# A change to a kernel

A Trainium2 kernel in raw Bass. Each change is traced through the code before it is run; then its result is given, and at the end why.

## The inputs

From the reference program:

~~~python
D_MODEL = 1024
BATCH = 1
SEQ = 256
DEPTH = 2
N_MIXERS = 3
GRID_W = 64
Q_BLOCK = 128
EPS = 1e-6
D_FF = 2816
FFN_RES = 0.5
DIFF_HEAD_DIM = 64
DIFF_HEADS = D_MODEL // (2 * DIFF_HEAD_DIM)
ROPE_THETA = 500000.0
ROPE_DIMS = DIFF_HEAD_DIM // 4
NA_HEAD_DIM = 64
NA_HEADS = D_MODEL // NA_HEAD_DIM
NA_WIN_H = 8
NA_WIN_W = 16
GQA_HEAD_DIM = 64
GQA_Q_HEADS = D_MODEL // GQA_HEAD_DIM
GQA_KV_HEADS = GQA_Q_HEADS // 4
AXIAL_THETA = 10000.0
N_A = len(range(0, DEPTH, N_MIXERS))
N_B = len(range(1, DEPTH, N_MIXERS))
N_C = len(range(2, DEPTH, N_MIXERS))
DEPTH_2 = 1
HEAD_DIM = 64
N_MOBA_HEADS = 8
N_FOX_HEADS = 8
MOBA_WIDTH = N_MOBA_HEADS * HEAD_DIM
FOX_WIDTH = N_FOX_HEADS * HEAD_DIM
MOBA_BLOCK = 256
MOBA_TOPK = 3
Q_CHUNK = 128
ROPE_DIM = HEAD_DIM // 4
D_FF_2 = 11 * D_MODEL // 4
CONV_WIDTH = 3
NORM_EPS = 1e-6
N_BRANCH = 2
NEG_INF = -1e30
IN_SPLITS = (MOBA_WIDTH, MOBA_WIDTH, MOBA_WIDTH, FOX_WIDTH, FOX_WIDTH, FOX_WIDTH, N_FOX_HEADS, N_BRANCH * D_MODEL)
def setup_inputs(seed=0):
    out = dict(first_inputs(seed))
    for name, value in second_inputs(seed + 1).items():
        if name != "x":
            out[name + "_2"] = value
    return out
def setup_inputs(seed=0):
    import zlib
    import numpy as np
    out = dict(_drawn_inputs(seed))
    spreads = {}
    factors = {'attn_norm_g_2': 8.0,
     'b_forget_2': 8.0,
     'b_gate_2': 5.538,
     'moba_q_norm_g_2': 8.0,
     'moba_k_norm_g_2': 8.0,
     'fox_q_norm_g_2': 8.0,
     'fox_k_norm_g_2': 8.0,
     'ffn_norm_g_2': 6.829,
     'ffn_conv_b_2': 8.0}
    for name, (base, spread) in spreads.items():
        noise = np.random.default_rng([zlib.crc32(name.encode()), seed]).standard_normal(out[name].shape)
        drawn = base * np.exp(spread * noise) if base else spread * noise
        out[name] = __import__('jax').numpy.asarray(drawn.astype(out[name].dtype))
    for name, factor in factors.items():
        out[name] = (out[name] * factor).astype(out[name].dtype)
    return out
~~~

## The kernel

This version passes the check below. Parts that the changes do not touch are left out, as marked.

~~~python
from contextlib import ExitStack
import concourse.bass as bass
from concourse import mybir
F32 = mybir.dt.float32
F32R = mybir.dt.float32r
ALU = mybir.AluOpType
ACT = mybir.ActivationFunctionType
AX_X = mybir.AxisListType.X
P = 128
S = 256
NT = S // P
D = 1024
KT = D // P
F = 2816
FC = 256
NCH = F // FC
FT = F // P
RING = 6
DMA2 = 32
UP = KT // 2
EPS = 1e-6
# ... lines 22 to 29 left out
B_ATTN, B_FFN, B_SUB, B_CONV, B_END = 0, 8, 16, 17, 17 + 4 * 22
def build(nc, x, norm_g, ffn1_wg, ffn1_wu, ffn1_wd, ffn2_wg, ffn2_wu, ffn2_wd, diff_w_in, diff_w_out,
# ... lines 32 to 36 left out
    with ctx:
        def sb(name, shape, dt=F32):
            return ctx.enter_context(nc.sbuf_tensor(name, shape, dt))
        def sem(name):
            return ctx.enter_context(nc.semaphore(name))
        raw = sb("raw", [P, RING, 2, 512])
        whi = sb("whi", [P, RING, 2, 512], F32R)
        wlo = sb("wlo", [P, RING, 2, 512], F32R)
# ... lines 45 to 47 left out
        thi = sb("thi", [P, 2, S], F32R)
        tlo = sb("tlo", [P, 2, S], F32R)
        qkv = sb("qkv", [P, NT, 3 * D])
        qT = sb("qT", [P, KT, S])
        kT = sb("kT", [P, KT, S])
        osb = sb("osb", [P, NT, D])
        kT1 = osb[:].rearrange("p t (k s) -> p (t k) s", s=S)
        sqa = sb("sqa", [P, D])
        aux = sb("aux", [P, 8192])
        gpost = sb("gpost", [P, D])
# ... lines 58 to 62 left out
        o_sb = qkv[:, :, 0:D]
# ... lines 64 to 67 left out
        lamp = sb("lamp", [P, 2, HD])
        lam = sb("lam", [P, 8])
# ... lines 70 to 76 stand in the diff
        nmx = sb("nmx", [P, 2, 2])
        rs = sb("rs", [P, NT, 16])
# ... lines 79 to 99 left out
        silu = qkv[:, 0, 0:512].rearrange("p (t c) -> p t c", t=NT)
        hs = qkv[:, 0, 512:1024].rearrange("p (t c) -> p t c", t=NT)
        ug = qkv[:, 0, 1024:2048].rearrange("p (t c) -> p t c", t=NT)
        cv0 = qkv[:, 1, 0:512].rearrange("p (f c) -> p f c", f=2)
        cv1 = qkv[:, 1, 512:1024].rearrange("p (f c) -> p f c", f=2)
        cv2 = qkv[:, 1, 1024:1536].rearrange("p (f c) -> p f c", f=2)
        cv3 = qkv[:, 1, 1536:2048].rearrange("p (f c) -> p f c", f=2)
        nab = aux[:, :].rearrange("p (t h c) -> p t h c", t=NT, h=NAH)
        gates = aux[:, 0:4096].rearrange("p (t c) -> p t c", t=NT)
# ... lines 109 to 112 left out
        ps = ctx.enter_context(nc.psum_tensor("ps", [P, 8, 512], F32))
        Y, Z = 0, 4
        scratch = nc.dram_tensor("rpb_scratch", (240, 127), F32, kind="Internal").ap()
        s_dma = [sem(f"unit_landed{i}") for i in range(RING)]
        s_hi = sem("hi_done")
        s_lo = sem("lo_done")
        s_used = sem("unit_used")
        s_cst = sem("ident_landed")
# ... lines 121 to 128 stand in the diff
        s_gev = sem("gains_ready")
        s_gp = sem("post_gain_landed")
        s_src = sem("xt_source_ready")
        s_tr = sem("xt_transposed")
        s_xh = sem("xt_hi")
        s_xl = sem("xt_lo")
        s_ssx = sem("pre_norm_sum")
        s_rx = sem("pre_norm_rstd")
        s_si = sem("silu_done")
        s_hc = sem("hidden_ready")
        s_ht = sem("hidden_transposed")
        s_hth = sem("hidden_hi")
        s_htl = sem("hidden_lo")
        s_ssy = sem("post_norm_sum")
        s_ry = sem("post_norm_rstd")
# ... lines 144 to 152 left out
        s_mx = sem("max_done")
# ... lines 154 to 189 left out
        s_ug = sem("up_copied")
# ... lines 191 to 193 left out
        s_cc = sem("conv_hidden")
        s_t1 = sem("conv_tap1_half")
        s_si2 = sem("conv_silu")
        s_out = sem("out_written")
        block = ctx.enter_context(nc.Block())
        def bank(b, t=0, w=2):
            return ps[:, b:b + w, :].rearrange("p b c -> p (b c)")
        def used(n0):
            return RING + n0 + 1
        def slot(n0):
            return n0 % RING
        def load(sp, n0, it, dsts_srcs):
            s = slot(n0)
            sp.wait_ge(s_lo, n0 + 1 + RING * it)
            for dst, src in dsts_srcs(raw[:, s]):
                sp.dma_start(dst, src).then_inc(s_dma[s], 16)
        def hi(act, n0, it=0):
            if isinstance(it, int) and n0 + RING * it >= N_UNITS:
                return
            s = slot(n0)
            act.wait_ge(s_dma[s], DMA2 * (n0 // RING + 1) + DMA2 * it)
            act.wait_ge(s_used, n0 + 1 + RING * it)
            nc.scalar.copy(whi[:, s], raw[:, s]).then_inc(s_hi, 1)
        def lo(dve, n0, it=0):
            if isinstance(it, int) and n0 + RING * it >= N_UNITS:
                return
            s = slot(n0)
            dve.wait_ge(s_hi, n0 + 1 + RING * it)
            nc.vector.tensor_tensor(wlo[:, s], raw[:, s], whi[:, s].bitcast(F32), ALU.subtract).then_inc(s_lo, 1)
        def mm3(outs, ahi, alo, s, i, start, stop):
            last = None
            for t in range(NT):
                c = slice(t * P, (t + 1) * P)
                nc.tensor.matmul(outs[t], ahi[:, c], whi[:, s, i], start=start, stop=False)
                nc.tensor.matmul(outs[t], ahi[:, c], wlo[:, s, i], start=False, stop=False)
                last = nc.tensor.matmul(outs[t], alo[:, c], whi[:, s, i], start=False, stop=stop)
# ... lines 230 to 236 stand in the diff
                k = 2 * j + i
                last = mm3([ps[:, b] for b in banks], xhi[:, k], xlo[:, k], s, i, k == 0, k == KT - 1)
            last.then_inc(s_used, 1)
            return last
        def row_unit(pe, n0, it, ahi, alo, base, start, stop):
            s = slot(n0)
            pe.wait_ge(s_lo, RING + n0 + 1 + RING * it)
# ... lines 244 to 276 stand in the diff
                    ins = nc.scalar.copy(xhi[:, 2 * b:2 * b + 2, :].rearrange("p k c -> p (k c)"), ps[:, Z + b])
                else:
                    for i in range(2):
# ... lines 280 to 285 stand in the diff
                if gain is None:
                    ins = nc.vector.tensor_tensor(xlo[:, 2 * b:2 * b + 2, :].rearrange("p k c -> p (k c)"), ps[:, Z + b],
                                                  xhi[:, 2 * b:2 * b + 2, :].rearrange("p k c -> p (k c)").bitcast(F32),
                                                  ALU.subtract)
                else:
                    for i in range(2):
                        ins = nc.vector.scalar_tensor_tensor(
# ... lines 293 to 299 stand in the diff
        def gainB(c0):
            return lambda k: gB[:, c0 + k:c0 + k + 1]
        def gain_sub(k):
            return gB[:, B_SUB:B_SUB + 1]
        def pre_act(act, r):
            for t in range(NT):
                nc.scalar.activation(sqa[:], h[:, t], ACT.Square, accum_out=ssx[:, t:t + 1]).then_inc(s_ssx, 1)
                act.wait_ge(s_ssx, 2 * r + t + 1)
        class Steps:
            def __init__(self, eng, s):
                self.eng, self.s, self.n = eng, s, 0
            def done(self, ins):
                ins.then_inc(self.s, 1)
                self.n += 1
                self.eng.wait_ge(self.s, self.n)
        def rstd(steps, out_, ss, n, factor=1.0):
            g = 1.0 / (factor * factor)
            w = out_.shape[-1]
            steps.done(nc.gpsimd.tensor_scalar(out_, ss, g / n, EPS * g, ALU.mult, ALU.add))
            return nc.gpsimd.tensor_tensor(out_, out_, nh[:, 0:w], ALU.pow)
# ... lines 320 to 333 stand in the diff
            pool.wait_ge(s_kz, 2 * m + 1)
            nc.gpsimd.memset(kT1[0:HD], 0.0).then_inc(s_kz, 1)
# ... lines 336 to 351 stand in the diff
            with eng.Fori(0, NCH - 1 if more else NCH - 2) as it:
                body(it)
# ... lines 354 to 364 left out
        def ffn_sp(sp, n0, wg, wu, wd, gain=None):
            for j in range(UP):
                gu_unit(sp, n0 + j, 0, j, 0, wg, wu)
            with sp.Fori(0, NCH - 1) as it:
                for j in range(UP):
                    gu_unit(sp, n0 + 4 + j, it, j, it + 1, wg, wu)
                for j in range(2):
                    down_unit(sp, n0 + 8 + j, it, wd, it * FC + j * P)
            if gain is not None:
# ... lines 374 to 385 stand in the diff
                pe.wait_ge(s_hc, 2 * b + 2 * c + 2)
                for j in range(2):
                    for t in range(NT):
# ... lines 389 to 452 stand in the diff
                for j in range(UP):
                    load(sp, n0 + UP * c + j, 0, lambda dst: [
                        (dst[:, i], w[(2 * j + i) * P:(2 * j + i + 1) * P, c0:c0 + 512]) for i in range(2)])
# ... lines 456 to 467 stand in the diff
        def tops_dve(dve, n0):
            for j in range(UP):
                lo(dve, n0 + RING + j)
        def evac_act(act, m, n0, e, r, order):
# ... lines 472 to 484 stand in the diff
            for j in range(plain):
                pe.wait_ge(s_xl, 4 * r + (first + j) // 2 + 1)
                row_unit(pe, n0 + j, 0, xhi[:, first + j], xlo[:, first + j], base, j == 0, j == kts - 1)
            if early:
                pe.wait_ge(s_xl, 4 * r + (first + kts - 1) // 2 + 1)
# ... lines 490 to 516 left out
        def qT_act(act, m):
            for bk in range(4):
                act.wait_ge(s_qt, 8 * m + bk + 1)
                nc.scalar.activation(qT[:, 2 * bk:2 * bk + 2, :].rearrange("p k c -> p (k c)"), ps[:, Y + bk],
                                     ACT.Copy, scale=HD ** -0.5).then_inc(s_qta, 1)
        def kT_act(act, m):
            for bk in range(4):
                act.wait_ge(s_qt, 8 * m + 4 + bk + 1)
                nc.scalar.copy(kT1[HD:P, 2 * bk:2 * bk + 2, :].rearrange("p k c -> p (k c)"),
                               ps[HD:P, Y + bk]).then_inc(s_kta, 1)
        def kT_dve(dve, m):
            for bk in range(4):
                dve.wait_ge(s_qt, 8 * m + 4 + bk + 1)
                nc.vector.tensor_copy(kT[0:HD, 2 * bk:2 * bk + 2, :].rearrange("p k c -> p (k c)"),
                                      ps[0:HD, Y + bk]).then_inc(s_ktv, 1)
        def attn_pe(pe, m, kind):
# ... lines 533 to 537 left out
            if kind == "b2":
                pe.wait_ge(s_idr, 2)
# ... lines 540 to 546 stand in the diff
                    o = ps[:, Z + i % 2, c * S:c * S + w]
                    fox = kind == "b2" and p >= 4
                    ins = nc.tensor.matmul(o, qT[:, p, t * P:(t + 1) * P], (kT, kT1)[c][:, p, 0:w], start=True, stop=not fox)
                    if fox:
                        pe.wait_ge(s_fr, 1)
                        ins = nc.tensor.matmul(o, cL[:, t * P:(t + 1) * P], cR[:, 2 * (p - 4) + c, 0:w], start=False, stop=True)
                    if kind == "b2":
                        ins = nc.tensor.matmul(ps[:, Z + i % 2, c * S + t * P:c * S + (t + 1) * P], identr, causr,
                                               start=False, stop=True, skip_group_check=True)
                ins.then_inc(s_sc, 1)
            def turn(i):
                p, t = TASKS[i]
                if i == 0:
                    pe.wait_ge(s_qa, 6 * m + 6)
                    pe.wait_ge(s_qv, 6 * m + 6)
                if kind == "diff":
                    pe.wait_ge(s_a, b + i + 1)
                else:
                    pe.wait_ge(s_ex, 2 * (b + i + 1))
                if i >= 2:
                    pe.wait_ge(s_ate, b + i - 1)
                for c in range(1 if kind == "diff" else 2):
                    for st in range(keys(kind, t)):
                        ins = nc.tensor.transpose(ps[:, Z + 2 + i % 2, (2 * c + st) * P:(2 * c + st + 1) * P],
                                                  ex[:, i % NEX, c, st * P:(st + 1) * P], ident)
                ins.then_inc(s_at, 1)
# ... lines 573 to 623 left out
        def attn_dve(dve, steps, m, kind):
            b = NTASK * m
            def head_sums(t):
# ... lines 627 to 629 left out
                for _ in range(2):
                    ins = nc.vector.tensor_tensor(sso[:, t, 0:8], sso[:, t, 0:8], ri[:, t, 0:8], ALU.mult)
                    if _ == 0:
                        steps.done(ins)
                ins.then_inc(s_ss, 1)
# ... lines 635 to 638 left out
            def normal(t):
                dve.wait_ge(s_pv, b + 8 * (t + 1))
                dve.wait_ge(s_ex, 2 * (b + 8 * (t + 1)))
# ... lines 642 to 651 stand in the diff
                    w = keys(kind, t) * P
                    dve.wait_ge(s_sc, b + i + 1)
                    sc = ps[:, Z + i % 2].rearrange("p (c k) -> p c k", c=2)[:, :, 0:w]
# ... lines 655 to 661 left out
                    nc.vector.tensor_reduce(nmx[:, i % 2], sc, AX_X, ALU.max, negate=True).then_inc(s_mx, 1)
                if i >= 1 and kind == "diff":
# ... lines 664 to 669 left out
                    nc.vector.scalar_tensor_tensor(out=ex[:, j % NEX, 0], in0=ex[:, j % NEX, 1], scalar=wgt[:, 1:2],
                                                   in1=ex[:, j % NEX, 0], op0=ALU.mult, op1=ALU.add).then_inc(s_a, 1)
# ... lines 672 to 682 left out
        def rope_dve(dve, steps, c0, groups):
            tmp = [qT[:, 0:4, :].rearrange("p k c -> p (k c)")[:, 0:groups * 16].rearrange("p (g c) -> p g c", c=16),
                   qT[:, 4:8, :].rearrange("p k c -> p (k c)")[:, 0:groups * 16].rearrange("p (g c) -> p g c", c=16)]
            for t in range(NT):
# ... lines 687 to 692 left out
                steps.done(nc.vector.tensor_tensor(tmp[1][:, :, 8:16], v[:, :, 0:8], psin, ALU.mult))
                last = nc.vector.tensor_tensor(v[:, :, 0:16], tmp[0], tmp[1], ALU.add)
                if t == 0:
# ... lines 696 to 708 stand in the diff
                    for j in range(2):
                        for t in range(NT):
# ... lines 711 to 734 stand in the diff
                for j in range(2):
                    nc.scalar.activation(cv0[:, j], ps[:, Z + 3, j * S:(j + 1) * S], ACT.Identity,
# ... lines 737 to 757 stand in the diff
            taps = gB[:, B_CONV:B_END].rearrange("p (k f) -> p k f", k=TAPS + 1)
            def conv(c):
# ... lines 760 to 762 left out
                for j in range(2):
                    nc.vector.scalar_tensor_tensor(out=cv0[:, j, 1:S], in0=ps[:, Z + 3, j * S:(j + 1) * S - 1],
                                                   scalar=cw[:, 1, j:j + 1], in1=cv0[:, j, 1:S],
                                                   op0=ALU.mult, op1=ALU.add).then_inc(s_t1, 1)
                for j in range(2):
                    dve.wait_ge(s_t1, 2 * c + 1 + j)
                    ins = nc.vector.scalar_tensor_tensor(out=cv0[:, j, 2:S], in0=ps[:, Z + 3, j * S:(j + 1) * S - 2],
                                                         scalar=cw[:, 0, j:j + 1], in1=cv0[:, j, 2:S],
                                                         op0=ALU.mult, op1=ALU.add)
# ... lines 772 to 786 stand in the diff
        at = 0
        for name, count in (("f0", 66), ("qkv0", 24), ("out0", 8), ("f1", 66), ("f2", 66), ("qkv1", 24), ("out1", 8),
# ... lines 789 to 791 left out
        ends = {1: 66, 2: 98, 3: 164, 4: 230, 5: 262, 6: 328, 7: 384, 8: 450}
        N_UNITS = ends.get(stage, 450)
# ... lines 794 to 801 stand in the diff
            i, j = POST[q]
            sp.dma_start(gpost[:], norm_g[i, j:j + 1, :].broadcast_to([P, D])).then_inc(s_gp, 16)
        @block.sync
        def _(sp):
# ... lines 806 to 812 stand in the diff
                post_gain(sp, 1)
                row_sp(sp, n["out0"], diff_w_out[0], D)
# ... lines 815 to 824 left out
            if stage >= 7:
# ... lines 826 to 828 left out
                row_sp(sp, n["bra"], w_branch_moba_2[0], 512)
                row_sp(sp, n["out2"], w_out_2[0], D)
# ... lines 831 to 840 stand in the diff
            pool.dma_start(rowsB[B_ATTN:B_ATTN + 8], attn_norm_g_2.rearrange("a (k c) -> (a k) c", c=P)).then_inc(s_rowsB, 16)
            pool.dma_start(rowsB[B_FFN:B_FFN + 8], ffn_norm_g_2.rearrange("a (k c) -> (a k) c", c=P)).then_inc(s_rowsB, 16)
# ... lines 843 to 846 left out
            nc.gpsimd.memset(nh[:], -0.5).then_inc(s_nh, 1)
# ... lines 848 to 895 left out
            if stage >= 7:
                pool.dma_start(bgate, b_gate_2.rearrange("a b c -> a (b c)").broadcast_to([P, 2 * D])).then_inc(s_aux2, 16)
# ... lines 898 to 905 left out
                for t in range(NT):
                    pool.wait_ge(s_ss, 2 + 2 * (t + 1))
                    rstd(steps, ro[:, t], sso[:, t], HD).then_inc(s_ro, 1)
# ... lines 909 to 911 left out
        def _(act):
# ... lines 913 to 931 stand in the diff
                    evac_act(act, m, n0, e, r, IN_ORDER)
# ... lines 933 to 935 left out
                tops_act(act, n0 + UP * 5)
# ... lines 937 to 943 stand in the diff
                qkv_act(0, n["qkv0"], 1)
                attn_act(act, 0, "diff")
                act.wait_ge(s_sub, 1)
# ... lines 947 to 980 stand in the diff
                for e in range(4):
                    tops_act(act, n0 + UP * e)
# ... lines 983 to 985 left out
                for k in range(4):
                    if k == 3:
                        act.wait_ge(s_ss, 3)
                    nc.scalar.activation(sq4[k], qkv[:, k // 2, (k % 2) * 1536:(k % 2) * 1536 + D],
                                         ACT.Square).then_inc(s_sq, 1)
# ... lines 991 to 995 left out
                nc.scalar.activation(lf[:, 1], lf[:, 1], ACT.Exp, scale=-1.0).then_inc(s_fe, 1)
# ... lines 997 to 1000 left out
                nc.scalar.copy(cH, ps[:, Y, 0:S]).then_inc(s_fh, 1)
# ... lines 1002 to 1007 left out
                xt_act(act, 9, None)
                act.wait_ge(s_g, 8)
# ... lines 1010 to 1022 stand in the diff
        def _(dve):
# ... lines 1024 to 1031 stand in the diff
            dve.wait_ge(s_cst2, 16)
            dve.wait_ge(s_rx, 1)
# ... lines 1034 to 1092 left out
            if stage >= 7:
# ... lines 1094 to 1151 left out
                nc.vector.tensor_tensor(cB[96:128], cH[96:128].bitcast(F32), ps[96:128, Y, 0:S], ALU.subtract).then_inc(s_fcv, 1)
# ... lines 1153 to 1160 left out
                nc.vector.tensor_tensor(cR[:], cB.unsqueeze(1).broadcast_to([P, 8, S]),
                                        head_row.unsqueeze(2).broadcast_to([P, 8, S]), ALU.mult).then_inc(s_fr, 1)
# ... lines 1163 to 1166 left out
                dve.wait_ge(s_used, used(n["brb"] + 3))
                dve.wait_ge(s_sg, 2)
                for t in range(NT):
# ... lines 1170 to 1182 stand in the diff
                    lo(dve, n["out2"] + RING + j)
                add_dve(dve, 8, n["out2"] + 7)
# ... lines 1185 to 1189 left out
        def _(pe):
            pe.sem_inc(s_used, RING)
# ... lines 1192 to 1198 stand in the diff
            ffn_pe(pe, 0, n["f0"], 0)
            def qkv_pe(m, n0, r, kind):
# ... lines 1201 to 1325 left out
~~~

## The check

Each version is built for the chip and then run in the instruction-level simulator with its race detector on. The run must end, and the outputs must be finite and agree with the reference within bounds. A version can fail by a data race, a semaphore race, a deadlock, NaN or inf, wrong values, a read of memory that it has not written, or a refusal by the build. The simulator fills memory that was never written with NaN and refuses most reads of bytes that still belong to an earlier tile. The race detector takes semaphore waits and drains, with what follows from them, as order. Queue order serves between TensorE's matmuls and transposes, except in the row-tile case below; on another engine it does not order a compute instruction's write after an earlier compute instruction's read, whatever the distance. It also counts as data races, when nothing orders them, two engines on one PSUM bank and 32-partition quadrant, reads included; two matmuls from different row tiles of one tiling mode into one bank and quadrant; and two Pool instructions in which different Q7 cores both read or both write the same 16 partitions, the cores being counted from each operand's start partition. A wait on an engine's compute instruction covers its earlier compute instructions. Most reads of SBUF or PSUM bytes last written under another tensor's name are refused, padding included.

## Change 1, to the kernel above

~~~diff
--- before.py
+++ after.py
@@ -70,7 +70,7 @@
         nh = sb("nh", [P, 32])
         ssx = sb("ssx", [P, NT])
         rx = sb("rx", [P, NT])
-        ssy = sb("ssy", [P, NT])
+        ssy = sb("ssy", [P, NT, 2])
         ry = sb("ry", [P, NT])
         sso = sb("sso", [P, NT, 32])
         ro = sb("ro", [P, NT, 32])
@@ -121,8 +121,8 @@
         s_cst2 = sem("consts_landed")
         s_rowsB = sem("rowsB_landed")
         s_idr = sem("f32r_consts_ready")
-        s_yt = sem("first_y_tile_done")
-        s_x = sem("x_landed")
+        s_yt = sem("y_bank_done")
+        s_x = [sem(f"x_landed{t}") for t in range(NT)]
         s_rows = sem("rows_landed")
         s_nh = sem("half_exponent_set")
         s_gT = sem("gains_transposed")
@@ -230,7 +230,7 @@
             return last
         def col_unit(pe, n0, it, j, banks, r=None):
             if r is not None:
-                pe.wait_ge(s_xl, 4 * r + max(j + 1, 2))
+                pe.wait_ge(s_xl, 4 * r + j + 1)
             s = slot(n0)
             pe.wait_ge(s_lo, RING + n0 + 1 + RING * it)
             for i in range(2):
@@ -244,33 +244,42 @@
             for i in range(2):
                 last = mm3([ps[:, base + i], ps[:, base + 2 + i]], ahi, alo, s, i, start, stop)
             last.then_inc(s_used, 1)
-        def last_rows(pe, n0, acts, base):
+        def last_rows(pe, n0, acts, base, ready=None):
             for u in range(2):
                 pe.wait_ge(s_lo, RING + n0 + u + 1)
-            for t in range(NT):
+            for idx in range(4):
+                t, i = idx // 2, idx % 2
                 c = slice(t * P, (t + 1) * P)
                 for u in range(2):
                     ahi, alo = acts[u]
-                    for i in range(2):
-                        o, w = ps[:, base + 2 * t + i], slot(n0 + u)
-                        nc.tensor.matmul(o, ahi[:, c], whi[:, w, i], start=False, stop=False)
-                        nc.tensor.matmul(o, ahi[:, c], wlo[:, w, i], start=False, stop=False)
-                        last = nc.tensor.matmul(o, alo[:, c], whi[:, w, i], start=False, stop=u == 1)
-                    if t == NT - 1:
+                    if idx == 0 and u == 1 and ready is not None:
+                        pe.wait_ge(*ready)
+                    o, w = ps[:, base + idx], slot(n0 + u)
+                    nc.tensor.matmul(o, ahi[:, c], whi[:, w, i], start=False, stop=False)
+                    nc.tensor.matmul(o, ahi[:, c], wlo[:, w, i], start=False, stop=False)
+                    last = nc.tensor.matmul(o, alo[:, c], whi[:, w, i], start=False, stop=u == 1)
+                    if idx == 3:
                         last.then_inc(s_used, 1)
                     elif u == 1:
                         last.then_inc(s_yt, 1)
+        def y_bank(eng, yt, last, idx):
+            if idx < 3:
+                eng.wait_ge(s_yt, 3 * (yt - 1) + idx + 1)
+            else:
+                eng.wait_ge(s_used, used(last))
         def xt_pe(pe, r, src, reverse=False):
             for t in range(NT):
-                if r:
-                    pe.wait_ge(s_src, 2 * (r - 1) + t + 1)
+                if r == 0:
+                    pe.wait_ge(s_x[t], 16)
                 for k in range(KT):
+                    if r and k % 4 == 0:
+                        pe.wait_ge(s_src, 4 * (r - 1) + 2 * t + k // 4 + 1)
                     o = ps[:, Z + k // 2, (k % 2) * S + t * P:(k % 2) * S + (t + 1) * P]
                     a = src[:, t, k * P:(k + 1) * P]
                     ins = nc.tensor.matmul(o, a, flip, start=True, stop=True) if reverse else nc.tensor.transpose(o, a, ident)
                     if t == NT - 1 and k % 2 == 1:
                         ins.then_inc(s_tr, 1)
-        def xt_act(act, r, gain):
+        def xt_act(act, r, gain, late=None):
             for b in range(4):
                 act.wait_ge(s_tr, 4 * r + b + 1)
                 if gain is None:
@@ -280,6 +289,8 @@
                         ins = nc.scalar.activation(xhi[:, 2 * b + i], ps[:, Z + b, i * S:(i + 1) * S], ACT.Copy,
                                                    scale=gain(2 * b + i))
                 ins.then_inc(s_xh, 1)
+                if b == 1 and late is not None:
+                    hi(act, late)
         def xt_dve(dve, r, gain, late=None):
             for b in range(4):
                 dve.wait_ge(s_xh, 4 * r + b + 1)
@@ -293,7 +304,7 @@
                             out=xlo[:, 2 * b + i], in0=ps[:, Z + b, i * S:(i + 1) * S], scalar=gain(2 * b + i),
                             in1=xhi[:, 2 * b + i].bitcast(F32), op0=ALU.mult, op1=ALU.subtract)
                 ins.then_inc(s_xl, 1)
-                if b == 0 and late is not None:
+                if b == 1 and late is not None:
                     lo(dve, late)
         def gainA(layer, j):
             return lambda k: gA[:, (layer * 6 + j) * KT + k:(layer * 6 + j) * KT + k + 1]
@@ -320,14 +331,15 @@
         def pre_pool(pool, steps, r):
             pool.wait_ge(s_ssx, 2 * r + 2)
             rstd(steps, rx[:], ssx[:], D).then_inc(s_rx, 1)
-        def post_act(act, q, yt, last):
-            act.wait_ge(s_yt, yt)
-            for t in range(NT):
-                if t:
-                    act.wait_ge(s_used, used(last))
-                    act.wait_ge(s_ssy, 2 * q + t)
-                nc.scalar.activation(sqa[:], bank(Y + 2 * t), ACT.Square, accum_out=ssy[:, t:t + 1]).then_inc(s_ssy, 1)
-                hi(act, last - 1 + t + RING)
+        def post_act(act, q, yt, last, factor):
+            for idx in range(4):
+                t, i = idx // 2, idx % 2
+                y_bank(act, yt, last, idx)
+                if idx >= 2:
+                    act.wait_ge(s_ssy, 4 * q + idx - 1)
+                nc.scalar.activation(sqa[:, i * 512:(i + 1) * 512], ps[:, Y + idx], ACT.Square,
+                                     scale=D ** -0.5 / factor, accum_out=ssy[:, t, i:i + 1]).then_inc(s_ssy, 1)
+            hi(act, last - 1 + RING)
         def zero_pool(pool, m, r):
             pool.wait_ge(s_rx, r + 1)
             nc.gpsimd.memset(kT[HD:P], 0.0).then_inc(s_kz, 1)
@@ -336,16 +348,21 @@
             pool.wait_ge(s_kz, 2 * m + 2)
         def post_pool(pool, steps, q, factor):
             for t in range(NT):
-                pool.wait_ge(s_ssy, 2 * q + t + 1)
-                rstd(steps, ry[:, t:t + 1], ssy[:, t:t + 1], D, factor).then_inc(s_ry, 1)
+                pool.wait_ge(s_ssy, 4 * q + 2 * t + 2)
+                steps.done(nc.gpsimd.tensor_scalar(ry[:, t:t + 1], ssy[:, t, 0:1], ssy[:, t, 1:2], EPS / (factor * factor),
+                                                   ALU.add, ALU.add))
+                nc.gpsimd.tensor_tensor(ry[:, t:t + 1], ry[:, t:t + 1], nh[:, 0:1], ALU.pow).then_inc(s_ry, 1)
         def post_dve(dve, steps, q, last):
             dve.wait_ge(s_gp, 16 * (q + 1))
             for t in range(NT):
-                dve.wait_ge(s_ssy, 2 * q + t + 1)
-                steps.done(nc.vector.tensor_tensor(osb[:, t], bank(Y + 2 * t), gpost[:], ALU.mult))
+                cols = [slice(0, 512), slice(512, 1024)]
+                for i in range(2):
+                    dve.wait_ge(s_ssy, 4 * q + 2 * t + i + 1)
+                    steps.done(nc.vector.tensor_tensor(osb[:, t, cols[i]], ps[:, Y + 2 * t + i], gpost[:, cols[i]], ALU.mult))
                 dve.wait_ge(s_ry, 2 * q + t + 1)
-                nc.vector.scalar_tensor_tensor(out=h[:, t], in0=osb[:, t], scalar=ry[:, t:t + 1], in1=h[:, t],
-                                               op0=ALU.mult, op1=ALU.add).then_inc(s_src, 1)
+                for i in range(2):
+                    nc.vector.scalar_tensor_tensor(out=h[:, t, cols[i]], in0=osb[:, t, cols[i]], scalar=ry[:, t:t + 1],
+                                                   in1=h[:, t, cols[i]], op0=ALU.mult, op1=ALU.add).then_inc(s_src, 1)
             lo(dve, last - 1 + RING)
         def chunks(eng, n0, body):
             more = n0 + 66 < N_UNITS
@@ -374,12 +391,30 @@
                 post_gain(sp, gain)
             for j in range(2):
                 down_unit(sp, n0 + 64 + j, 0, wd, (NCH - 1) * FC + j * P)
-        def gate_up(pe, n0, it, r=None):
-            for j in range(UP):
-                col_unit(pe, n0 + j, it, j, [Z, Z + 1], r)
-        def down(pe, n0, it, start, stop):
-            for j in range(2):
-                row_unit(pe, n0 + j, it, thi[:, j], tlo[:, j], Y, start and j == 0, stop and j == 1)
+        def gate_up(pe, n0, it, units=range(UP), r=None, base=Z):
+            for j in units:
+                col_unit(pe, n0 + j, it, j, [base, base + 1], r)
+        def ffn_pe_with(pe, f, n0, r, turn):
+            b = 2 * NCH * f
+            gate_up(pe, n0, 0, r=r, base=Y + 2)
+            gate_up(pe, n0 + 4, 0, range(2))
+            turn(0)
+            gate_up(pe, n0 + 4, 0, range(2, UP))
+            def body(it, start):
+                pe.wait_ge(s_htl, b + 2 * it + 2)
+                row_unit(pe, n0 + 8, it, thi[:, 0], tlo[:, 0], Y, start, False)
+                turn(it + 1)
+                row_unit(pe, n0 + 9, it, thi[:, 1], tlo[:, 1], Y, False, False)
+            body(0, True)
+            with pe.Fori(1, NCH - 1) as it:
+                gate_up(pe, n0 + 4, it)
+                body(it, False)
+            pe.wait_ge(s_htl, b + 2 * NCH - 1)
+            last_rows(pe, n0 + 64, [(thi[:, j], tlo[:, j]) for j in range(2)], Y, (s_htl, b + 2 * NCH))
+        def rows_used(eng, n0, c, j):
+            if isinstance(c, int) and c == 0:
+                return
+            eng.wait_ge(s_used, used(n0 + 8 + j) - RING + RING * c)
         def ffn_pe(pe, f, n0, r):
             b = NCH * f
             def hidden_t(c):
@@ -389,64 +424,59 @@
                         ins = nc.tensor.transpose(ps[:, Z + 2, j * S + t * P:j * S + (t + 1) * P],
                                                   hs[:, t, j * P:(j + 1) * P], ident)
                 ins.then_inc(s_ht, 1)
-            gate_up(pe, n0, 0, r)
-            hidden_t(0)
-            def body(it, start):
-                gate_up(pe, n0 + 4, it)
-                pe.wait_ge(s_htl, b + it + 1)
-                down(pe, n0 + 8, it, start, False)
-                hidden_t(it + 1)
-            body(0, True)
-            with pe.Fori(1, NCH - 1) as it:
-                body(it, False)
-            pe.wait_ge(s_htl, b + NCH)
-            last_rows(pe, n0 + 64, [(thi[:, j], tlo[:, j]) for j in range(2)], Y)
+            ffn_pe_with(pe, f, n0, r, hidden_t)
         def ffn_act(act, f, n0, r):
             b = NCH * f
-            def swish(last):
+            def swish(last, base=Z):
                 act.wait_ge(s_used, used(last))
                 for t in range(NT):
-                    nc.scalar.activation(silu[:, t], ps[:, Z + t, 0:FC], ACT.Silu, scale=rx[:, t:t + 1]).then_inc(s_si, 1)
-            def hidden(c):
-                act.wait_ge(s_ht, b + c + 1)
-                nc.scalar.copy(thi[:, :, :].rearrange("p f c -> p (f c)"), ps[:, Z + 2]).then_inc(s_hth, 1)
+                    nc.scalar.activation(silu[:, t], ps[:, base + t, 0:FC], ACT.Silu, scale=rx[:, t:t + 1]).then_inc(s_si, 1)
+            def hidden(c, j):
+                if j == 0:
+                    act.wait_ge(s_ht, b + c + 1)
+                rows_used(act, n0, c, j)
+                nc.scalar.copy(thi[:, j], ps[:, Z + 2, j * S:(j + 1) * S]).then_inc(s_hth, 1)
             for j in range(3):
                 hi(act, n0 + RING + j)
             act.wait_ge(s_rx, r + 1)
-            swish(n0 + 3)
+            swish(n0 + 3, Y + 2)
             hi(act, n0 + RING + 3)
-            hidden(0)
+            hidden(0, 0)
+            hidden(0, 1)
             def body(it):
                 for j in range(3):
                     hi(act, n0 + RING + 4 + j, it)
                 swish(n0 + 7 + RING * it)
-                for j in range(3, 6):
-                    hi(act, n0 + RING + 4 + j, it)
-                hidden(it + 1)
+                hi(act, n0 + RING + 7, it)
+                for j in range(2):
+                    hidden(it + 1, j)
+                    hi(act, n0 + RING + 8 + j, it)
             chunks(act, n0, body)
         def ffn_dve(dve, f, n0):
             b = NCH * f
-            def gated(c):
+            def gated(c, base=Z):
                 for t in range(NT):
                     dve.wait_ge(s_si, 2 * b + 2 * c + t + 1)
-                    nc.vector.scalar_tensor_tensor(out=hs[:, t], in0=ps[:, Z + t, FC:2 * FC], scalar=rx[:, t:t + 1],
+                    nc.vector.scalar_tensor_tensor(out=hs[:, t], in0=ps[:, base + t, FC:2 * FC], scalar=rx[:, t:t + 1],
                                                    in1=silu[:, t], op0=ALU.mult, op1=ALU.mult).then_inc(s_hc, 1)
-            def hidden(c):
-                dve.wait_ge(s_hth, b + c + 1)
-                nc.vector.tensor_tensor(tlo[:, :, :].rearrange("p f c -> p (f c)"), ps[:, Z + 2],
-                                        thi[:, :, :].rearrange("p f c -> p (f c)").bitcast(F32), ALU.subtract).then_inc(s_htl, 1)
+            def hidden(c, j):
+                dve.wait_ge(s_hth, 2 * b + 2 * c + j + 1)
+                nc.vector.tensor_tensor(tlo[:, j], ps[:, Z + 2, j * S:(j + 1) * S], thi[:, j].bitcast(F32),
+                                        ALU.subtract).then_inc(s_htl, 1)
             for j in range(3):
                 lo(dve, n0 + RING + j)
-            gated(0)
+            gated(0, Y + 2)
             lo(dve, n0 + RING + 3)
-            hidden(0)
+            hidden(0, 0)
+            hidden(0, 1)
             def body(it):
                 for j in range(3):
                     lo(dve, n0 + RING + 4 + j, it)
                 gated(it + 1)
-                for j in range(3, 6):
-                    lo(dve, n0 + RING + 4 + j, it)
-                hidden(it + 1)
+                lo(dve, n0 + RING + 7, it)
+                for j in range(2):
+                    hidden(it + 1, j)
+                    lo(dve, n0 + RING + 8 + j, it)
             chunks(dve, n0, body)
         def chunk_sp(sp, n0, w, cols):
             for c, c0 in enumerate(cols):
@@ -456,12 +486,14 @@
         def row_sp(sp, n0, w, rows):
             for j in range(rows // P):
                 down_unit(sp, n0 + j, 0, w, j * P)
+        def chunk_bank(e):
+            return Y + 2 if e == 0 else Z + 2 * (e % 2)
         def chunk_pe(pe, m, n0, e, units, r=None):
             if e >= 2:
                 pe.wait_ge(s_qa, 6 * m + e - 1)
                 pe.wait_ge(s_qv, 6 * m + e - 1)
             for j in units:
-                col_unit(pe, n0 + UP * e + j, 0, j, [Z + 2 * (e % 2), Z + 2 * (e % 2) + 1], r)
+                col_unit(pe, n0 + UP * e + j, 0, j, [chunk_bank(e), chunk_bank(e) + 1], r)
         def tops_act(act, n0):
             for j in range(UP):
                 hi(act, n0 + RING + j)
@@ -472,13 +504,13 @@
             act.wait_ge(s_used, used(n0 + UP * e + 3))
             if e == 0:
                 act.wait_ge(s_rx, r + 1)
-            nc.scalar.activation(qkv[:, 0, order[e] * 512:(order[e] + 1) * 512], ps[:, Z + 2 * (e % 2)], ACT.Copy,
+            nc.scalar.activation(qkv[:, 0, order[e] * 512:(order[e] + 1) * 512], ps[:, chunk_bank(e)], ACT.Copy,
                                  scale=rx[:, 0:1]).then_inc(s_qa, 1)
         def evac_dve(dve, m, n0, e, r, order):
             dve.wait_ge(s_used, used(n0 + UP * e + 3))
             if e == 0:
                 dve.wait_ge(s_rx, r + 1)
-            nc.vector.tensor_scalar(qkv[:, 1, order[e] * 512:(order[e] + 1) * 512], ps[:, Z + 2 * (e % 2) + 1],
+            nc.vector.tensor_scalar(qkv[:, 1, order[e] * 512:(order[e] + 1) * 512], ps[:, chunk_bank(e) + 1],
                                     rx[:, 1:2], None, ALU.mult).then_inc(s_qv, 1)
         def proj_pe(pe, n0, r, kts, base, first=0, early=True):
             plain = kts - 2 if early else kts
@@ -540,7 +572,9 @@
                 pe.wait_ge(s_g, 8)
             def scores(i):
                 p, t = TASKS[i]
-                if i >= 2:
+                if i >= 2 and kind == "na":
+                    pe.wait_ge(s_mx, b + i - 1)
+                elif i >= 2:
                     pe.wait_ge(s_ex, 2 * (b + i - 1))
                 w = keys(kind, t) * P
                 for c in range(2):
@@ -642,10 +676,12 @@
                 steps.done(nc.vector.reciprocal(ri[:, t], rs[:, t]))
                 scaled(t, ri[:, t], 16)
             def scaled(t, by, groups):
-                nc.vector.tensor_tensor(o_sb[:, t].rearrange("p (g c) -> p g c", g=groups),
-                                        bank(Y + 2 * t).rearrange("p (g c) -> p g c", g=groups),
-                                        by.unsqueeze(2).broadcast_to([P, groups, D // groups]),
-                                        ALU.mult).then_inc(s_src, 1)
+                g = groups // 2
+                for i in range(2):
+                    nc.vector.tensor_tensor(o_sb[:, t, i * 512:(i + 1) * 512].rearrange("p (g c) -> p g c", g=g),
+                                            ps[:, Y + 2 * t + i].rearrange("p (g c) -> p g c", g=g),
+                                            by[:, i * g:(i + 1) * g].unsqueeze(2).broadcast_to([P, g, 512 // g]),
+                                            ALU.mult).then_inc(s_src, 1)
             for i in range(NTASK + 1):
                 if i < NTASK:
                     p, t = TASKS[i]
@@ -696,13 +732,12 @@
                     steps.done(last)
             last.then_inc(s_qr, 1)
         def add_dve(dve, yt, last):
-            dve.wait_ge(s_yt, yt)
-            for t in range(NT):
-                if t:
-                    dve.wait_ge(s_used, used(last))
-                nc.vector.tensor_tensor(h[:, t], h[:, t], bank(Y + 2 * t), ALU.add).then_inc(s_src, 1)
+            for idx in range(4):
+                c = slice((idx % 2) * 512, (idx % 2 + 1) * 512)
+                y_bank(dve, yt, last, idx)
+                nc.vector.tensor_tensor(h[:, idx // 2, c], h[:, idx // 2, c], ps[:, Y + idx], ALU.add).then_inc(s_src, 1)
         def conv_ffn_pe(pe):
-            b, n0 = NCH * 4, n["f4"]
+            n0 = n["f4"]
             def turn(c):
                 pe.wait_ge(s_ug, 2 * c + 2)
                 for g in range(2):
@@ -711,24 +746,13 @@
                             ins = nc.tensor.transpose(ps[:, Z + 2 + g, j * S + t * P:j * S + (t + 1) * P],
                                                       ug[:, t, g * FC + j * P:g * FC + (j + 1) * P], ident)
                 ins.then_inc(s_ut, 1)
-            gate_up(pe, n0, 0, 11)
-            turn(0)
-            def body(it, start):
-                gate_up(pe, n0 + 4, it)
-                pe.wait_ge(s_htl, b + it + 1)
-                down(pe, n0 + 8, it, start, False)
-                turn(it + 1)
-            body(0, True)
-            with pe.Fori(1, NCH - 1) as it:
-                body(it, False)
-            pe.wait_ge(s_htl, b + NCH)
-            last_rows(pe, n0 + 64, [(thi[:, j], tlo[:, j]) for j in range(2)], Y)
+            ffn_pe_with(pe, 4, n0, 11, turn)
         def conv_ffn_act(act):
-            b, n0 = NCH * 4, n["f4"]
-            def copy_up(last):
+            n0 = n["f4"]
+            def copy_up(last, base=Z):
                 act.wait_ge(s_used, used(last))
                 for t in range(NT):
-                    nc.scalar.activation(ug[:, t], ps[:, Z + t], ACT.Copy, scale=rx[:, t:t + 1]).then_inc(s_ug, 1)
+                    nc.scalar.activation(ug[:, t], ps[:, base + t], ACT.Copy, scale=rx[:, t:t + 1]).then_inc(s_ug, 1)
             def conv(c):
                 act.wait_ge(s_ut, c + 1)
                 act.wait_ge(s_cw, c + 1)
@@ -737,21 +761,28 @@
                                          scale=cw[:, 2, j:j + 1], bias=cw[:, 3, j:j + 1]).then_inc(s_c0, 1)
                 act.wait_ge(s_c1, c + 1)
                 nc.scalar.activation(cv1, cv0, ACT.Silu).then_inc(s_si2, 1)
-                act.wait_ge(s_cc, c + 1)
-                nc.scalar.copy(thi[:], cv2).then_inc(s_hth, 1)
+            def hidden(c, j):
+                if j == 0:
+                    act.wait_ge(s_cc, c + 1)
+                rows_used(act, n0, c, j)
+                nc.scalar.copy(thi[:, j], cv2[:, j]).then_inc(s_hth, 1)
             act.wait_ge(s_rx, 8)
             for j in range(3):
                 hi(act, n0 + RING + j)
-            copy_up(n0 + 3)
+            copy_up(n0 + 3, Y + 2)
             hi(act, n0 + RING + 3)
             conv(0)
+            hidden(0, 0)
+            hidden(0, 1)
             def body(it):
                 for j in range(3):
                     hi(act, n0 + RING + 4 + j, it)
                 copy_up(n0 + 7 + RING * it)
-                for j in range(3, 6):
-                    hi(act, n0 + RING + 4 + j, it)
+                hi(act, n0 + RING + 7, it)
                 conv(it + 1)
+                for j in range(2):
+                    hidden(it + 1, j)
+                    hi(act, n0 + RING + 8 + j, it)
             chunks(act, n0, body)
         def conv_ffn_dve(dve, steps):
             b, n0 = NCH * 4, n["f4"]
@@ -772,15 +803,21 @@
                 ins.then_inc(s_c1, 1)
                 dve.wait_ge(s_si2, c + 1)
                 nc.vector.tensor_tensor(cv2, cv1, ps[:, Z + 2].rearrange("p (f c) -> p f c", f=2), ALU.mult).then_inc(s_cc, 1)
-                dve.wait_ge(s_hth, b + c + 1)
-                nc.vector.tensor_tensor(tlo[:], cv2, thi[:].bitcast(F32), ALU.subtract).then_inc(s_htl, 1)
+            def hidden(c, j):
+                dve.wait_ge(s_hth, 2 * b + 2 * c + j + 1)
+                nc.vector.tensor_tensor(tlo[:, j], cv2[:, j], thi[:, j].bitcast(F32), ALU.subtract).then_inc(s_htl, 1)
             for j in range(4):
                 lo(dve, n0 + RING + j)
             conv(0)
+            hidden(0, 0)
+            hidden(0, 1)
             def body(it):
-                for j in range(6):
+                for j in range(4):
                     lo(dve, n0 + RING + 4 + j, it)
                 conv(it + 1)
+                for j in range(2):
+                    hidden(it + 1, j)
+                    lo(dve, n0 + RING + 8 + j, it)
             chunks(dve, n0, body)
             add_dve(dve, 9, n0 + 65)
         n = {}
@@ -794,8 +831,8 @@
         ffn_w = [(ffn1_wg[0], ffn1_wu[0], ffn1_wd[0]), (ffn2_wg[0], ffn2_wu[0], ffn2_wd[0]),
                  (ffn1_wg[1], ffn1_wu[1], ffn1_wd[1]), (ffn2_wg[1], ffn2_wu[1], ffn2_wd[1])]
         POST = [(0, 1), (0, 3), (0, 5), (1, 1), (1, 3), (1, 5)]
-        POST_SRC = [2 * r for r in (1, 3, 4, 5, 7, 8)]
-        FINAL_SRC = {1: 2, 2: 6, 3: 8, 4: 10, 5: 14, 6: 16, 7: 22}.get(stage, 24)
+        POST_SRC = [4 * r for r in (1, 3, 4, 5, 7, 8)]
+        FINAL_SRC = {1: 4, 2: 12, 3: 16, 4: 20, 5: 28, 6: 32, 7: 44}.get(stage, 48)
         def post_gain(sp, q):
             if q >= 1:
                 sp.wait_ge(s_src, POST_SRC[q - 1])
@@ -806,7 +843,7 @@
             sp.dma_start(cst[:, 0:P], const_pack[:, 0:P]).then_inc(s_cst, 16)
             sp.dma_start(rowsA, norm_g.rearrange("i j (k c) -> (i j k) c", c=P)).then_inc(s_rows, 16)
             for t in range(NT):
-                sp.dma_start(h[:, t], x[0, t * P:(t + 1) * P, :]).then_inc(s_x, 16)
+                sp.dma_start(h[:, t], x[0, t * P:(t + 1) * P, :]).then_inc(s_x[t], 16)
             ffn_sp(sp, n["f0"], *ffn_w[0], 0)
             if stage >= 2:
                 chunk_sp(sp, n["qkv0"], diff_w_in[0], [512 * c for c in range(6)])
@@ -831,10 +868,11 @@
             if stage >= 8:
                 up = w_ffn_up_2[0]
                 ffn_sp(sp, n["f4"], up[:, 0:F], up[:, F:2 * F], w_ffn_down_2[0])
-            for t in range(NT):
-                sp.wait_ge(s_src, FINAL_SRC - 1 + t)
-                sp.dma_start(out[0, t * P:(t + 1) * P, :], h[:, t]).then_inc(s_out, 16)
-            sp.wait_ge(s_out, 32)
+            for idx in range(4):
+                t, c = idx // 2, slice((idx % 2) * 512, (idx % 2 + 1) * 512)
+                sp.wait_ge(s_src, FINAL_SRC - 3 + idx)
+                sp.dma_start(out[0, t * P:(t + 1) * P, c], h[:, t, c]).then_inc(s_out, 16)
+            sp.wait_ge(s_out, 64)
         @block.gpsimd
         def _(pool):
             steps = Steps(pool, s_p)
@@ -913,19 +951,21 @@
             act.wait_ge(s_gT, 1)
             nc.scalar.copy(gA[:], ps[:, Y, 0:96]).then_inc(s_gev, 1)
             act.wait_ge(s_gev, 1)
+            act.wait_ge(s_dma[0], DMA2)
+            nc.scalar.copy(whi[:, 0], raw[:, 0]).then_inc(s_hi, 1)
             xt_act(act, 0, gainA(0, 0))
-            for i in range(2):
-                act.wait_ge(s_dma[i], DMA2)
-                nc.scalar.copy(whi[:, i], raw[:, i]).then_inc(s_hi, 1)
+            act.wait_ge(s_dma[1], DMA2)
+            nc.scalar.copy(whi[:, 1], raw[:, 1]).then_inc(s_hi, 1)
             act.wait_ge(s_gT, 2)
             nc.scalar.copy(gB[:], ps[:, Y + 1, 0:B_END]).then_inc(s_gev, 1)
-            act.wait_ge(s_x, 32)
+            for t in range(NT):
+                act.wait_ge(s_x[t], 16)
             pre_act(act, 0)
             for i in range(2, RING):
                 act.wait_ge(s_dma[i], DMA2)
                 nc.scalar.copy(whi[:, i], raw[:, i]).then_inc(s_hi, 1)
             ffn_act(act, 0, n["f0"], 0)
-            post_act(act, 0, 1, n["f0"] + 65)
+            post_act(act, 0, 1, n["f0"] + 65, 0.5)
             def qkv_act(m, n0, r):
                 for e in range(5):
                     tops_act(act, n0 + UP * e)
@@ -937,7 +977,7 @@
                 kT_act(act, m)
                 evac_act(act, m, n0, 5, r, IN_ORDER)
             if stage >= 2:
-                xt_act(act, 1, gainA(0, 2))
+                xt_act(act, 1, gainA(0, 2), n["f0"] + 65 + RING)
                 pre_act(act, 1)
                 act.wait_ge(s_lsum, 1)
                 nc.scalar.activation(lam[:, 2:4], lam[:, 0:2], ACT.Exp).then_inc(s_lexp, 1)
@@ -947,34 +987,34 @@
                 xt_act(act, 2, gain_sub)
                 for j in range(6):
                     hi(act, n["out0"] + RING + j)
-                post_act(act, 1, 2, n["out0"] + 7)
+                post_act(act, 1, 2, n["out0"] + 7, 1.0)
             if stage >= 3:
-                xt_act(act, 3, gainA(0, 4))
+                xt_act(act, 3, gainA(0, 4), n["out0"] + 7 + RING)
                 pre_act(act, 2)
                 ffn_act(act, 1, n["f1"], 2)
-                post_act(act, 2, 3, n["f1"] + 65)
+                post_act(act, 2, 3, n["f1"] + 65, 0.5)
             if stage >= 4:
-                xt_act(act, 4, gainA(1, 0))
+                xt_act(act, 4, gainA(1, 0), n["f1"] + 65 + RING)
                 pre_act(act, 3)
                 ffn_act(act, 2, n["f2"], 3)
-                post_act(act, 3, 4, n["f2"] + 65)
+                post_act(act, 3, 4, n["f2"] + 65, 0.5)
             if stage >= 5:
-                xt_act(act, 5, gainA(1, 2))
+                xt_act(act, 5, gainA(1, 2), n["f2"] + 65 + RING)
                 pre_act(act, 4)
                 qkv_act(1, n["qkv1"], 4)
                 attn_act(act, 1, "na")
                 xt_act(act, 6, None)
                 for j in range(6):
                     hi(act, n["out1"] + RING + j)
-                post_act(act, 4, 5, n["out1"] + 7)
+                post_act(act, 4, 5, n["out1"] + 7, 1.0)
             if stage >= 6:
-                xt_act(act, 7, gainA(1, 4))
+                xt_act(act, 7, gainA(1, 4), n["out1"] + 7 + RING)
                 pre_act(act, 5)
                 ffn_act(act, 3, n["f3"], 5)
-                post_act(act, 5, 6, n["f3"] + 65)
+                post_act(act, 5, 6, n["f3"] + 65, 0.5)
             if stage >= 7:
                 n0, ng = n["qkv2"], n["gates"]
-                xt_act(act, 8, gainB(B_ATTN))
+                xt_act(act, 8, gainB(B_ATTN), n["f3"] + 65 + RING)
                 pre_act(act, 6)
                 act.wait_ge(s_wf, 16)
                 nc.scalar.copy(wfh[:], wf[:]).then_inc(s_wfh, 1)
@@ -1010,13 +1050,13 @@
                 for g in (1, 0):
                     nc.scalar.activation(gates[:, :, g * D:(g + 1) * D], gates[:, :, g * D:(g + 1) * D],
                                          ACT.Sigmoid).then_inc(s_sg, 1)
-                for j in range(8):
+                for j in range(7):
                     hi(act, n["brb"] + RING + j)
-                xt_act(act, 10, None)
-                for j in range(8):
+                xt_act(act, 10, None, n["bra"] + RING + 3)
+                for j in range(7):
                     hi(act, n["out2"] + RING + j)
             if stage >= 8:
-                xt_act(act, 11, gainB(B_FFN))
+                xt_act(act, 11, gainB(B_FFN), n["out2"] + RING + 7)
                 pre_act(act, 7)
                 conv_ffn_act(act)
         @block.vector
@@ -1024,8 +1064,10 @@
             steps = Steps(dve, s_v)
             dve.sem_inc(s_lo, RING)
             dve.wait_ge(s_gev, 1)
+            dve.wait_ge(s_hi, 1)
+            nc.vector.tensor_tensor(wlo[:, 0], raw[:, 0], whi[:, 0].bitcast(F32), ALU.subtract).then_inc(s_lo, 1)
             xt_dve(dve, 0, gainA(0, 0))
-            for i in range(RING):
+            for i in range(1, RING):
                 dve.wait_ge(s_hi, i + 1)
                 nc.vector.tensor_tensor(wlo[:, i], raw[:, i], whi[:, i].bitcast(F32), ALU.subtract).then_inc(s_lo, 1)
             dve.wait_ge(s_cst, 16)
@@ -1170,13 +1212,13 @@
                     steps.done(nc.vector.tensor_tensor(osb[:, t], gates[:, t, D:2 * D], bank(Z + 2 * t), ALU.mult))
                 for j in range(2):
                     lo(dve, n["bra"] + RING + j)
-                dve.wait_ge(s_yt, 7)
-                for t in range(NT):
-                    if t:
-                        dve.wait_ge(s_used, used(n["bra"] + 3))
-                    steps.done(nc.vector.tensor_tensor(sqa[:], gates[:, t, 0:D], bank(Y + 2 * t), ALU.mult))
-                    nc.vector.tensor_tensor(osb[:, t], osb[:, t], sqa[:], ALU.add).then_inc(s_src, 1)
-                    dve.wait_ge(s_src, 18 + t + 1)
+                for idx in range(4):
+                    t, c = idx // 2, slice((idx % 2) * 512, (idx % 2 + 1) * 512)
+                    y_bank(dve, 7, n["bra"] + 3, idx)
+                    if idx >= 2:
+                        dve.wait_ge(s_src, 36 + idx - 1)
+                    steps.done(nc.vector.tensor_tensor(sqa[:, c], gates[:, t, c], ps[:, Y + idx], ALU.mult))
+                    nc.vector.tensor_tensor(osb[:, t, c], osb[:, t, c], sqa[:, c], ALU.add).then_inc(s_src, 1)
                 lo(dve, n["bra"] + RING + 2)
                 xt_dve(dve, 10, None, n["bra"] + RING + 3)
                 for j in range(6):
@@ -1192,7 +1234,6 @@
             pe.wait_ge(s_cst, 16)
             pe.wait_ge(s_rows, 16)
             nc.tensor.transpose(ps[:, Y, 0:96], rowsA, ident[0:96, 0:96]).then_inc(s_gT, 1)
-            pe.wait_ge(s_x, 32)
             xt_pe(pe, 0, h)
             pe.wait_ge(s_rowsB, 80)
             nc.tensor.transpose(ps[:, Y + 1, 0:B_END], rowsB, ident[0:B_END, 0:B_END]).then_inc(s_gT, 1)
~~~

### Trace

1. Hunks in order.
- `ssy` becomes [P, 2, 2]; `s_x` becomes one semaphore per token tile.
- `col_unit`: wait on `s_xl` is `4r+j+1`.
- `last_rows` goes bank by bank, three `s_yt` increments and two `s_used`; new `y_bank`.
- `xt_pe`: waits on `s_x[t]` or on four `s_src` counts per round; `xt_act`/`xt_dve`: late `hi`/`lo` at b = 1.
- `post_act`, `post_pool`, `post_dve`: per bank Y+idx; `s_ssy` and `s_src` count 4 per round; new rstd arithmetic.
- `ffn_pe_with`, `rows_used`: chunk 0 into Y+2, Y+3; `turn` moved between the down units.
- `ffn_act`/`ffn_dve` `hidden(c, j)`: halves of bank Z+2, `s_hth`/`s_htl` doubled.
- `chunk_bank`: chunk 0 into Y+2, Y+3.
- `scores`: kind "na" waits on `s_mx`.
- `scaled`, `add_dve`: split by bank.
- Conv FFN: the same restructuring, `hidden` from `cv2`.
- `POST_SRC`, `FINAL_SRC` doubled; four output DMAs, `s_out` 64.
- ACT and DVE prologues: unit 0 split first; stage 7 counts.

2. Build. `ssy` grows by 8 bytes per partition, one semaphore is added. The Pool `tensor_scalar` has only SBUF operands, one fp32 pointer scalar `ssy[:, t, 1:2]` and one immediate. Each new VectorE instruction has at most one PSUM tensor input. The printed lines break no operand rule.

3. Prologue. `xt_pe(pe, 0, h)` waits `s_x[t]` at 16 before reading `h[:, t]`; one DMA feeds each semaphore. ACT waits `s_dma[0]` at 32, copies `whi[:, 0]`, `s_hi` = 1; DVE waits `s_hi` 1 and raises `s_lo` from 6 to 7. Can chunk 0 write a bank that `xt_act`/`xt_dve` still read? Chunk 0 now goes to banks 2 and 3, the transposes sit in 4 to 7. Unit j reads `xhi[:, 2j:2j+2]`, written for b = j, and waits `s_xl` j+1. Units 4 and 5 write banks 4 and 5 after unit 3 has waited `s_xl` 4, which follows all reads of those banks. Closed by that wait.

4. First FFN, start, n0 = 0, f = 0. ACT `swish(3, Y + 2)` waits `s_used` 10 (unit 3) and reads bank 2, then bank 3. DVE `gated(0, Y + 2)` reads bank 2 after `s_si` 1 and bank 3 after `s_si` 2, so the engines overlap only on different banks. `turn(0)` waits `s_hc` 2, writes bank 6 and sets `s_ht` = 1. `row_unit` 8 later starts banks 0 to 3; the reads of 2 and 3 precede it through that `s_hc` wait.

5. The split `hidden`, c = 0. ACT issues `hidden(0, 0)`: wait `s_ht` 1, then `nc.scalar.copy(thi[:, j], ps[:, Z + 2, j * S:(j + 1) * S]).then_inc(s_hth, 1)` on columns 0:256 of bank 6, `s_hth` = 1. `hidden(0, 1)` follows at once: j is not 0, and `rows_used` returns for c = 0, so it has no wait; it reads columns 256:512 of bank 6. DVE `hidden(0, 0)` waits `s_hth` at `2*0 + 2*0 + 0 + 1` = 1 and reads columns 0:256 of bank 6, all 128 partitions. Does anything order this DVE read with the second ACT read? DVE waits only for the first copy, and ACT waits on nothing from DVE between its copies. Both are released by the end of the first copy. The Trainium skill, "PSUM — Partial Sum Buffer", states that a ScalarE read and a VectorE read on one bank and quadrant collide even on disjoint columns, and the check counts such a pair. Before the change one copy took the whole bank and DVE waited for it. This is an unordered pair on bank 6 in all four quadrants.

6. The same pair inside the loop, c = 1. Before `hidden(1, 1)` ACT runs `hi(14)` (`s_dma`, `s_used` 15) and waits `s_used` at `used(9) - 6 + 6` = 16. The load of unit 14 waited `s_lo` 15, the `lo` of unit 8, which precedes DVE `hidden(1, 0)`. Unit 9 on PE follows `s_htl` 2 and `s_hc` 4, both older than DVE `hidden(1, 0)`. No path leads from that DVE read to the ACT read, so the pair recurs on each trip.

7. Can the FFN hang before or after that? ACT trip 0: `hi` 10, 11, 12 need `s_used` 11 to 13 (units 4 to 6); `swish(7)` needs 14. PE unit 8 needs `s_htl` 2 and `lo(8)`, `turn(1)` needs `s_hc` 4, unit 9 needs `lo(9)`, issued before DVE `hidden(0, 0)`. Trip 1: units 10 to 13 need `lo` up to 13, issued in DVE trip 0; unit 14 needs `s_htl` 4. Trip 9: units 58 to 63, `turn(10)`; `last_rows` waits `s_htl` 21, then 22 before its first use of `thi[:, 1]`. `hi` covers up to 69 in the loop, 70 in `post_act`, 71 late in `xt_act`, and the next block starts at 72. The tail of `chunks` is left out. The printed waits form no cycle.

8. Overwrites of `thi`. `hidden(1, 0)` waits `s_used` 15 (unit 8, the reader of `thi[:, 0]`), `hidden(1, 1)` waits 16 (unit 9). `tlo` follows through `s_hth`. `turn(it + 1)` rewrites bank 6 after `s_htl` 2·it+2. All three are ordered.

9. Post norm, q = 0. ACT reads banks 0, 1, 2 after `s_yt` 1, 2, 3 and bank 3 after `used(65)` = 72. DVE reads bank idx after `s_ssy` idx+1, when ACT has left it. The `sqa` half is rewritten after `s_ssy` idx−1. Values: the squares sum to ss/(D·f²), plus EPS/f², the expression that `rstd` formed with g = 1/f².

10. `s_src` counts. Round r waits 4(r−1)+1 to 4r; round 10 waits 37 to 40, matching `36 + idx - 1`; twelve rounds give 48 = `FINAL_SRC`; the output DMAs wait 45 to 48 and `s_out` reaches 64. In stage 7, seven `hi` cover brb+6 to brb+12 and the late one is bra+9.

11. Remaining places. Conv `hidden` reads `cv2` in SBUF, so the bank rule does not touch it. Whether `s_mx` covers the last read of the score bank for "na" is decided in lines left out. The calls of `last_rows` in `proj_pe` are left out too. These come stages later.

12. Weighing. No refusal or hang shows ahead of the first FFN. The pair in step 5 lacks order on every schedule and arises in chunk 0 of the first FFN, before any later doubt. The forecast is a data race: ScalarE and VectorE reading PSUM bank Z+2 with nothing between them.

Verdict before the run: it fails with a data race (chance of passing: 4 in 100).

### Result

The version failed with a data race.

~~~text
PsumBankConflict: PSUM bank conflict (core 0): DVE READ(ps) and the earlier Activation READ(ps) both use PSUM bank 6, partitions 0-31, and nothing orders them: the earlier instruction is Activation instruction #26 and engine DVE is only synchronized with Activation instructions through #25.
Prior Instruction I-1155 : ACT TensorCopy out=[dt.float32r@thi_set+256:[[512, 128], [1, 256]]] in=[dt.float32@ps_set+3328:[[4096, 128], [1, 256]]]  update:S[hidden_hi]++1
Current Instruction I-2646 : DVE TensorTensor wait:S[hidden_hi]>=1 out=[dt.float32r@tlo_set:[[512, 128], [1, 256]]] in=[dt.float32@ps_set+3072:[[4096, 128], [1, 256]], dt.float32@thi_set:[[512, 128], [1, 256]]] op=AluOpType.subtract  update:S[hidden_lo]++1
~~~

## Trying a fix

Step 5 found it: Activation instruction #26 is `hidden(0, 1)` reading `ps` at +3328, and DVE, at `hidden_hi` 1, knows only #25 while reading +3072 in bank 6. Putting each half in its own bank, 6 and 7, also cures step 6's pair and keeps the halves overlapping.

~~~diff
--- before.py
+++ after.py
@@ -422,5 +422,5 @@
                 for j in range(2):
                     for t in range(NT):
-                        ins = nc.tensor.transpose(ps[:, Z + 2, j * S + t * P:j * S + (t + 1) * P],
+                        ins = nc.tensor.transpose(ps[:, Z + 2 + j, t * P:(t + 1) * P],
                                                   hs[:, t, j * P:(j + 1) * P], ident)
                 ins.then_inc(s_ht, 1)
@@ -436,5 +436,5 @@
                     act.wait_ge(s_ht, b + c + 1)
                 rows_used(act, n0, c, j)
-                nc.scalar.copy(thi[:, j], ps[:, Z + 2, j * S:(j + 1) * S]).then_inc(s_hth, 1)
+                nc.scalar.copy(thi[:, j], ps[:, Z + 2 + j, 0:S]).then_inc(s_hth, 1)
             for j in range(3):
                 hi(act, n0 + RING + j)
@@ -462,5 +462,5 @@
             def hidden(c, j):
                 dve.wait_ge(s_hth, 2 * b + 2 * c + j + 1)
-                nc.vector.tensor_tensor(tlo[:, j], ps[:, Z + 2, j * S:(j + 1) * S], thi[:, j].bitcast(F32),
+                nc.vector.tensor_tensor(tlo[:, j], ps[:, Z + 2 + j, 0:S], thi[:, j].bitcast(F32),
                                         ALU.subtract).then_inc(s_htl, 1)
             for j in range(3):
~~~

DVE reads bank 6 after `s_hth` 1 while ACT reads bank 7; DVE enters 7 after `s_hth` 2. The next `turn` follows the chunk's second `s_htl`, and the first follows `s_xl` 4, so bank 7 is free both times. No count or allocation grows. What remains is a later fault this one hid, above all the `s_mx` wait for "na" and the stage 7 lines left out; the printed counts agree, so a pass is likelier. Chance of passing: 82 in 100.

The patched version passed the check.

The run confirms that the patched version passes the whole check, so no later fault shows in it; it was not run on a chip. The patch cures the fault: the two reads now use different banks, with no wait added. It gives up no part of the change and no overlap, and only takes bank 7 as well in the plain FFN. The three hunks belong together and were tested only together.

## Why change 1 failed

Two engines on one PSUM bank and quadrant need an order between them, even when both only read and their columns are disjoint. The check states this rule, and the Trainium skill, "PSUM — Partial Sum Buffer", agrees. Before the change, one ACT copy read the whole bank and DVE waited for it.

A chip would likely be harmed (not run): both reads follow the first copy closely, and that page reports status 1004 and mostly wrong data for colliding readers.

The trace in hindsight. Step 5 decided the case and holds.

Step 6's recurrence inside the loop was not reported on its own, since the run stopped at the first pair. It is the same pair one chunk later, and the patched version removes both. The trace named no second fault.

Step 7 rested on the left-out tail of `chunks`. Step 11 left open the `s_mx` wait for "na" and the `last_rows` calls in `proj_pe`. The patched version keeps all of these unchanged and passes, which settles them for the check only.

To carry over. When a whole-bank PSUM read that a second engine waits for is split into pieces with a count per piece, check whether the second engine's first piece can overlap the first engine's next piece in the same bank and quadrant. Disjoint columns do not separate them.
